# A change to a kernel

A Trainium2 kernel in raw Bass. Each change is traced through the code before it is run; then its result is given, and at the end why.

## The inputs

From the reference program:

~~~python
D_MODEL = 1024
BATCH = 1
SEQ = 256
DEPTH = 2
CTX_LEN = 256
GRID_W = 64
EPS = 1e-6
N_MOD = 9
D_FF = 2816
FNET_GROUPS = 4
FNET_GROUP_DIM = 128
FNET_DIM = FNET_GROUPS * FNET_GROUP_DIM
NA_HEADS = 8
NA_HEAD_DIM = 64
NA_DIM = NA_HEADS * NA_HEAD_DIM
NA_KH = 8
NA_KW = 16
AB_IN_DIM = FNET_DIM + 3 * NA_DIM
AB_OUT_DIM = FNET_DIM + NA_DIM
MLA_HEADS = 8
MLA_NOPE = 128
MLA_ROPE = 64
MLA_V = 128
MLA_Q_RANK = 384
MLA_KV_RANK = 128
MLA_IN_DIM = MLA_Q_RANK + MLA_KV_RANK + MLA_ROPE
ROPE_BASE = 10000.0
Q_BLOCK = 128
N_EVEN = (DEPTH + 1) // 2
N_ODD = DEPTH // 2
DEPTH_2 = 1
ATTN_GROUPS = ((128, 1), (512, 4), (2048, 16))
N_ATTN_GROUPS = 3
HEADS_PER_GROUP = 8
HEAD_DIM_A = 64
ATTN_GROUP_WIDTH = HEADS_PER_GROUP * HEAD_DIM_A
ATTN_QKV_WIDTH = N_ATTN_GROUPS * ATTN_GROUP_WIDTH
DN_HEADS = 8
DN_HEAD_DIM = 128
DN_WIDTH = DN_HEADS * DN_HEAD_DIM
CONV_WIDTH = 4
CHUNK = 64
N_EXPERT_GROUPS = 4
EXPERTS_PER_GROUP = 4
N_EXPERTS = N_EXPERT_GROUPS * EXPERTS_PER_GROUP
def setup_inputs(seed=0):
    out = dict(first_inputs(seed))
    for name, value in second_inputs(seed + 1).items():
        if name != "x":
            out[name + "_2"] = value
    return out
def setup_inputs(seed=0):
    import zlib
    import numpy as np
    out = dict(_drawn_inputs(seed))
    spreads = {}
    factors = {'norm_g': 3.672,
     'ab_rpb': 8.0,
     'mla_g_q': 8.0,
     'mla_g_kv': 8.0,
     'q_norm_2': 5.176,
     'k_norm_2': 8.0,
     'dn_out_norm_2': 2.88,
     'b_router_group_2': 5.364,
     'b_router_expert_2': 8.0,
     'norm_ple_2': 18.278}
    for name, (base, spread) in spreads.items():
        noise = np.random.default_rng([zlib.crc32(name.encode()), seed]).standard_normal(out[name].shape)
        drawn = base * np.exp(spread * noise) if base else spread * noise
        out[name] = __import__('jax').numpy.asarray(drawn.astype(out[name].dtype))
    for name, factor in factors.items():
        out[name] = (out[name] * factor).astype(out[name].dtype)
    return out
~~~

## The kernel

This version passes the check below. Parts that the changes do not touch are left out, as marked.

~~~python
from contextlib import ExitStack, contextmanager
import numpy as np
import concourse.bass as bass
from concourse import mybir
F32 = mybir.dt.float32
F32R = mybir.dt.float32r
ALU = mybir.AluOpType
ACT = mybir.ActivationFunctionType
AX = mybir.AxisListType
P = 128
D = 1024
KT = D // P
SEQ = 256
TOK = 2 * SEQ
QT = SEQ // P
# ... lines 16 to 20 left out
NEG = -1e30
# ... lines 22 to 46 left out
FIRST, COUNT, READS = {}, {}, {}
# ... lines 48 to 84 left out
def host_constants():
    i = np.arange(P)
    eye = np.eye(P)
    half = (i[:, None] // 64 == i[None, :] // 64).astype(float)
# ... lines 89 to 109 left out
    add = [np.where(o, 0.0, NEG) for o in ok]
# ... lines 111 to 113 left out
    up = np.where(i[None, :] >= i[:, None], 0.0, NEG)
# ... lines 115 to 129 left out
def chunk_maker(inputs):
# ... lines 131 to 139 left out
    def up(g, u):
# ... lines 141 to 181 left out
def host_inputs(inputs):
    f = {k: np.asarray(v) for k, v in inputs.items()}
    cols = lambda v: v.reshape(-1, P).T
# ... lines 185 to 199 left out
    bias = np.where(inside, f["ab_rpb"][0][:, ri, ci], np.float32(NEG))
    bias = bias.reshape(8, QT, P, SEQ).transpose(2, 0, 1, 3)
    tall = lambda w: w.reshape(KT, P, -1).transpose(1, 0, 2).reshape(P, -1)
    w_small = np.concatenate([tall(f["w_in_2"][0][:, 8704:8720]), tall(np.concatenate(
# ... lines 204 to 206 left out
    out.update(params=np.concatenate([params[n] for n, _ in PARAMS], 1), x_t=x, bias=bias,
               ple=feat(f["p_2"][0, 0]), w_small=w_small)
    return {k: np.ascontiguousarray(v) for k, v in out.items()}
PHASES = ["ada", "ffn0", "mixer_a", "ffn1", "ffn2", "mla", "ffn3", "final", "attn_b", "delta", "merge", "moe", "ple"]
def build_program(nc, dram, out, last_phase="ple"):
    ctx = ExitStack()
    phases = PHASES[:PHASES.index(last_phase) + 1]
    with ctx:
        def sb(name, shape, dt=F32):
            return ctx.enter_context(nc.sbuf_tensor(name, shape, dt))
        def sem(name):
            return ctx.enter_context(nc.semaphore(name))
        x = sb("x", [P, KT, TOK])
        raw = [sb(f"raw{s}", [P, UNIT]) for s in range(SLOTS)]
        whi = [sb(f"whi{s}", [P, UNIT], F32R) for s in range(SLOTS)]
        wlo = [sb(f"wlo{s}", [P, UNIT], F32R) for s in range(SLOTS)]
        H = KT * TOK
        A = FF_TILES * TOK
        h_at = nc.sbuf_base
        h_all = sb("h_all", [P, 2 * H], F32R)
        a_at = nc.sbuf_base
        a_all = sb("a_all", [P, 2 * A], F32R)
        assert h_at % 32 == 0 and a_at == h_at + 8 * H and nc.sbuf_base == a_at + 8 * A
        base = sb("base", [P, 3 * P])
        par = sb("par", [P, NPAR])
        gbuf = [sb(f"gbuf{j}", [P, TOK]) for j in range(2)]
        std = [sb(f"std{j}", [P, TOK]) for j in range(2)]
        sqb = gbuf
        small_hi, small_lo = sb("small_hi", [P, 288], F32R), sb("small_lo", [P, 288], F32R)
# ... lines 236 to 242 stand in the diff
        hwork = nc.alloc_sbuf_tensor_at("hwork", [P, 2 * H], F32, offset=h_at)
        def W(at, *shape):
            n = int(np.prod(shape))
            return view(work[:, at:at + n], shape)
        def R(at, *shape):
            n = int(np.prod(shape))
            return view(a_all[:, at:at + n], shape)
        def view(ap, shape):
            if len(shape) == 1:
                return ap
            if len(shape) == 2:
                return ap.rearrange("p (a b) -> p a b", a=shape[0])
            return ap.rearrange("p (a b c) -> p a b c", a=shape[0], b=shape[1])
        h_hi, h_lo = (view(h_all[:, j * H:(j + 1) * H], (KT, TOK)) for j in range(2))
# ... lines 257 to 263 left out
        lin = ctx.enter_context(nc.psum_tensor("lin", [P, 4, 512], F32))
# ... lines 265 to 268 left out
        units_done = sem("units_done")
        lin_read = [sem(f"lin_read{b}") for b in range(4)]
# ... lines 271 to 273 left out
        def S(name):
            if name not in made:
                made[name] = sem(name)
            return made[name]
        A_U, A_Q, A_K, A_V = (j * 2048 for j in range(4))
        A_DFT, A_BIAS, A_FV, A_P, A_PT, A_CAT = 8192, 9472, 13568, 14592, 15616, 16640
        M_CQ, M_CKV, M_KR, M_QR = 0, 768, 1280, 1792
        M_CQH, M_CQL, M_CKH, M_CKL = 2816, 3584, 4352, 4864
        M_KRR, M_QRR, M_QN, M_KN, M_V, M_P, M_PT, M_ROPE, M_O = (
            5376, 5888, 6912, 8960, 13056, 17152, 18176, 19200, 19840)
        B_QK, B_V, B_BANDS, B_P, B_PT, B_OA = 0, 6144, 9216, 10368, 11904, 13440
        OA_HI, OA_LO = 20480, 21504
        D_CV, D_Z, D_A, D_T, D_TT, D_Q1, D_AT, D_TMP = 0, 6144, 8192, 10240, 12288, 14336, 16384, 18432
        C_GATE, C_M, C_MH, C_ML, OB_HI, OB_LO = 10240, 14336, 16384, 18432, 0, 2048
        h_wide = view(hwork[:, 0:H], (KT, TOK))
        def delta_table(n):
            return h_wide[:, n // 2, SEQ + (n % 2) * P:SEQ + (n % 2 + 1) * P]
        def softmax_items(kind):
            items = []
            for h in range(8):
                half, t2 = slice(64 * (h % 2), 64 * (h % 2) + 64), h // 2
                for qt in range(QT):
                    q0 = qt * P
                    if kind == "window":
                        q, k, v = W(A_Q, 4, TOK), W(A_K, 4, TOK), W(A_V, 4, 512)
                        bias = W(A_BIAS, 8, QT * SEQ)[:, h, qt * SEQ:(qt + 1) * SEQ]
# ... lines 300 to 346 left out
        NORMS = {
            "ffn0": (0, TOK, "load"), "mixer_a": (1, TOK, "down0"), "ffn1": (2, TOK, "ab_out"),
            "ffn2": (3, TOK, "down1"), "mla": (4, TOK, "down2"), "ffn3": (5, SEQ, "mla_o"),
            "final": (6, SEQ, "down3"), "attn_b": (7, SEQ, "final"), "moe": (8, SEQ, "b_out"),
            "ple": (9, SEQ, "exp_down"),
        }
        def squares_of(phase):
            return W(4096, KT, TOK) if NORMS[phase][2] in ("ab_out", "mla_o", "b_out") else h_wide
        def norm_gain(phase, k, s):
            if phase in ("ffn0", "mixer_a", "ffn1", "ffn2", "mla", "ffn3"):
# ... lines 357 to 362 stand in the diff
            return 12 if stage.startswith("down") else 16 if stage == "exp_down" else 4
        def width(stage, j):
            return 6 * P if stage.startswith("down") and j % 3 == 2 else SIZES[stage]
        beta, alpha, minus_abs, soft, decay_rate, gate = (
            view(small[:, 32:48], (2, 8)), view(small[:, 48:64], (2, 8)), view(small[:, 64:80], (2, 8)),
            view(small[:, 80:96], (2, 8)), small[:, 96:104], view(small[:, 112:128], (2, 8)))
        cum, minus_cum, tail, grown, minus_grown = (
            view(small[:, 128:144], (2, 8)), view(small[:, 144:160], (2, 8)), small[:, 160:168],
            small[:, 168:176], small[:, 176:184])
        v_rows = view(hwork[:, H:2 * H], (KT, TOK))[:, :, SEQ:TOK]
# ... lines 373 to 379 left out
        def scalar_delta(act, group_norm):
            with act.Fori(0, 6) as i:
                for j in range(4):
                    act.wait_ge(lin_read[j], i + READS["b_conv"][j] + 1)
                    act.activation(wide(W(D_CV, 24, SEQ)[:, bass.ds(i * 4 + j, 1)]), gbuf[j % 2][:, 0:SEQ], ACT.Silu)\
                        .then_inc(S("conv_done"), 1)
            with act.Fori(0, 2) as i:
                for j in range(4):
                    act.wait_ge(units_done, i * 4 + FIRST["b_z"] + j + 1)
                    act.activation(wide(W(D_Z, 8, SEQ)[:, bass.ds(i * 4 + j, 1)]), lin[:, j, 0:SEQ], ACT.Silu)\
                        .then_inc(lin_read[j], 1)
# ... lines 391 to 410 left out
            for m in range(4 * LEVELS):
# ... lines 412 to 414 left out
                act.activation(W(D_Q1, 2, 512)[:, m % 2], lin[:, m % 2], ACT.Copy).then_inc(S("q1_read"), 1)
            act.wait_ge(S("delta_o_read"), 4)
            group_norm("delta_out")
        def vector_delta(dve, own, link, parts, begin, through, split, group_norm):
            def conv_turn(i, j):
# ... lines 420 to 425 left out
                dve.wait_ge(units_done, i * 4 + FIRST["b_conv"] + j + 1)
# ... lines 427 to 433 left out
                ins.then_inc(lin_read[j], 1)
# ... lines 435 to 450 left out
            dve.tensor_tensor(tail, pair[0][:, 1, 16:24], cum[:, 0], ALU.subtract).then_inc(S("cum_ready"), 1)
            dve.wait_ge(S("grown_ready"), 1)
            link(dve.scalar_tensor_tensor(minus_grown, grown, -1.0, beta[:, 1], ALU.mult, ALU.mult))
            for r in range(6):
                dve.wait_ge(S("turn_full"), r + 1)
                for c in range(4):
                    h, n = (2 * r + c // 2, c % 2) if r < 4 else (4 * (r - 4) + c, 0)
                    dst = v_rows[:, h, n * P:(n + 1) * P] if r < 4 else k_tail[:, h]
# ... lines 459 to 461 left out
            dve.wait_ge(S("delta_tables_in"), 16)
# ... lines 463 to 536 left out
        def vector_moe(dve, own, link):
# ... lines 538 to 540 left out
            dve.wait_ge(S("desc_in"), 16)
# ... lines 542 to 553 left out
            dve.tensor_tensor(r_exp, gl, b4(gmax), ALU.subtract).then_inc(S("router_step"), 1)
# ... lines 555 to 565 left out
            dve.tensor_tensor(e2, m2, m1, ALU.subtract).then_inc(S("router_step"), 1)
# ... lines 567 to 580 left out
        def load_unit(sp, stage, i, j):
# ... lines 582 to 587 left out
            elif FIRST[stage] < SPLIT0 or (isinstance(i, int) and u < SPLIT0 + SLOTS):
                sp.wait_ge(units_done, u - SLOTS + 1)
# ... lines 590 to 611 left out
        INNER = {"up0": 0, "up1": FF_TILES, "up2": 2 * FF_TILES, "up3": 3 * FF_TILES, "exp_up": 4 * FF_TILES}
        PHASE_STAGES = {
            "ada": ["ada"], "ffn0": ["up0", "down0"], "mixer_a": ["ab_uqk", "ab_v", "ab_out"],
            "ffn1": ["up1", "down1"], "ffn2": ["up2", "down2"],
            "mla": ["mla_in", "mla_uq", "mla_uk", "mla_uv", "mla_o"], "ffn3": ["up3", "down3"], "final": [],
            "attn_b": ["b_qk", "b_v"], "delta": ["b_conv", "b_z", ], "merge": ["b_gates", "branch_a", "branch_b", "b_out"],
            "moe": ["exp_up", "exp_down"], "ple": ["ple_gate", "ple_w"],
        }
        @block.sync
        def _(sp):
            for name, dst in (("params", par[:, :]), ("c_base", base[:, :])):
                sp.dma_start(dst, dram[name]).then_inc(S("params_in"), 16)
            sp.dma_start(x[:, :, :], dram["x_t"]).then_inc(S("x_in"), 16)
            for ph in phases:
                for stage in PHASE_STAGES[ph]:
# ... lines 627 to 650 stand in the diff
            item = [0]
            group = [0]
            squares = [0]
            def done_here(ins):
                act.wait_ge(act_own, own.inc(ins))
            def norm(ph):
                n, cols, src = NORMS[ph]
                for k in range(KT):
                    if src == "load":
# ... lines 660 to 683 stand in the diff
                    act.wait_ge(units_done, i * 4 + FIRST[stage] + j + 1)
                    act.activation(place(i * 4 + j), lin[:, b, 0:cols], func, scale=scale).then_inc(lin_read[b], 1)
                n = COUNT[stage] // 4
                if n > 1:
# ... lines 688 to 693 left out
            def ffn(stage, cols):
                with act.Fori(0, COUNT[stage] // 4) as i:
                    for j in range(2):
                        g = 2 * j
                        act.wait_ge(units_done, i * 4 + FIRST[stage] + g + 1)
                        act.wait_ge(inner_ready, i * 2 + INNER[stage] + j + 1)
                        act.activation(gbuf[j][:, 0:cols], lin[:, g, 0:cols], ACT.Silu).then_inc(lin_read[g], 1)
            def group_norm(kind):
                items = group_norms(kind)
                buf = {}
                def square(n):
                    for src in items[n][0]:
# ... lines 706 to 708 left out
                        act.activation(sqb[q % 2][:, 0:src.shape[1]], src, ACT.Square).then_inc(S("group_sq"), 1)
                        squares[0] += 1
                def root(n):
                    sources, _, inv, _ = items[n]
                    cols = sources[0].shape[1]
                    g = group[0]
                    act.wait_ge(S("group_summed"), buf[n])
# ... lines 716 to 722 stand in the diff
                for n in range(len(items) + 1):
                    if n < len(items):
                        square(n)
                        buf[n] = squares[0]
                    if n:
                        root(n - 1)
            def softmaxes(kind, p_at, pt_at, p_len):
                items = softmax_items(kind)
                N = len(items)
                for t in range(N + 1):
                    if t < N:
# ... lines 734 to 738 left out
                        act.activation(W(p_at, 2, p_len)[:, t % 2, 0:cols], pair[t % 2].rearrange("p a b -> p (a b)")[:, 0:cols],
                                       ACT.Exp, bias=small[:, 16 + n % 2:17 + n % 2], scale=scale,
                                       accum_out=small[:, 18 + n % 2:19 + n % 2]).then_inc(S("exp_ready"), 1)
                    if t:
# ... lines 743 to 746 left out
                        act.activation(W(pt_at, 2, p_len)[:, (t - 1) % 2, 0:cols],
                                       lin.rearrange("p a b -> p (a b)")[:, 0:cols], ACT.Copy)\
# ... lines 749 to 751 left out
            act.activation(cond[:, :, :], view(P_("cond"), (KT, 2)), ACT.Silu).then_inc(S("cond_ready"), 1)
            row = W(0, 2, 512)
            with act.Fori(0, 18) as i:
                for j in range(2):
                    act.wait_ge(units_done, i * 8 + 4 * j + 4)
                    act.wait_ge(S("ada_turned"), i * 2 + j + 1)
                    act.activation(row[0:2, j, :], lin[0:2, j, :], ACT.Copy).then_inc(lin_read[j], 1)
            for ph in phases:
# ... lines 760 to 763 left out
                if ph == "mixer_a":
                    copy_out("ab_uqk", TOK, lambda j: W(A_U, 12, TOK)[:, bass.ds(j, 1)].rearrange("p a t -> p (a t)"))
                    for b in range(4):
                        act.wait_ge(units_done, FIRST["ab_v"] + 4)
                        act.activation(W(A_V, 4, 512)[:, b], lin[:, b], ACT.Copy).then_inc(lin_read[b], 1)
# ... lines 769 to 775 left out
                if ph == "mla":
                    for j in range(5):
                        act.wait_ge(units_done, FIRST["mla_in"] + j + 1)
                        cols = SEQ if j < 3 else TOK
                        dst = W(M_CQ, 3, SEQ)[:, j] if j < 3 else W(M_CKV if j == 3 else M_KR, TOK)
                        act.activation(dst, lin[:, j % 4, 0:cols], ACT.Copy).then_inc(lin_read[j % 4], 1)
                    act.wait_ge(lin_read[0], READS["mla_in end"][0])
                    act.wait_ge(lin_read[3], READS["mla_in end"][3])
                    group_norm("mla")
                    for n in range(12):
                        act.wait_ge(units_done, FIRST["mla_uq"] + n // 2 + 1)
                        dst = W(M_QN, 8, SEQ)[:, n] if n < 8 else W(M_QR, 4, SEQ)[:, n - 8]
                        act.activation(dst, lin[:, n % 4, 0:SEQ], ACT.Copy).then_inc(lin_read[n % 4], 1)
                    for n in range(8):
                        act.wait_ge(units_done, FIRST["mla_uk"] + n // 4 + 1)
                        act.activation(W(M_KN, 8, TOK)[:, n], lin[:, n % 4], ACT.Copy).then_inc(lin_read[n % 4], 1)
                    for n in range(8):
                        act.wait_ge(units_done, FIRST["mla_uv"] + n // 4 + 1)
                        act.activation(W(M_V, 4, 1024)[:, n % 4, (n // 4) * 512:(n // 4 + 1) * 512], lin[:, n % 4],
                                       ACT.Copy).then_inc(lin_read[n % 4], 1)
                    softmaxes("mla", M_P, M_PT, 512)
                if ph == "attn_b":
                    copy_out("b_qk", SEQ, lambda j: W(B_QK, 24, SEQ)[:, bass.ds(j, 1)].rearrange("p a t -> p (a t)"))
                    for nb in range(3):
                        for tt in range(2):
                            b = 2 * (nb % 2) + tt
                            act.wait_ge(units_done, FIRST["b_v"] + 4 * nb + 4)
                            act.activation(W(B_V, QT, 1536)[:, tt, nb * 512:(nb + 1) * 512], lin[:, b], ACT.Copy)\
                                .then_inc(lin_read[b], 1)
# ... lines 805 to 819 left out
            act.dma_start(out, x[:, :, 0:out.shape[2]]).then_inc(S("out_done"), 16)
            act.wait_ge(S("out_done"), 16)
        @block.vector
        def _(dve):
            own = Tally(vec)
            item, group = [0], [0]
            def link(ins):
                dve.wait_ge(vec, own.inc(ins))
            def split(stage, i, j):
# ... lines 829 to 833 left out
                dve.wait_ge(units_done, u - SLOTS + 1)
# ... lines 835 to 862 left out
            def parts(hi, lo, src, sem_):
                link(dve.tensor_copy(hi, src))
                dve.tensor_tensor(lo, src, hi.bitcast(F32), ALU.subtract).then_inc(sem_, 1)
            def norm(ph):
# ... lines 867 to 892 stand in the diff
                experts = stage == "exp_up"
                dve.wait_ge(units_done, i * 4 + FIRST[stage] + j + 1)
                dve.wait_ge(lin_read[j - 1], i + READS[stage][j - 1] + 1)
                g = gbuf[p][:, 0:cols]
# ... lines 897 to 900 left out
                dve.tensor_tensor(g, g, lin[:, j, 0:cols], ALU.mult).then_inc(lin_read[j], 1)
                dve.wait_ge(lin_read[j], i + READS[stage][j] + 1)
                hi, lo = (e_hi, e_lo) if experts else (a_hi, a_lo)
                at = lambda v: (v[:, t, 0:cols] if isinstance(t, int)
                                else v[:, bass.ds(t, 1), 0:cols].rearrange("p a t -> p (a t)"))
                link(dve.tensor_copy(at(hi), g))
                dve.tensor_tensor(at(lo), g, at(hi).bitcast(F32), ALU.subtract).then_inc(inner_ready, 1)
            def ffn_up(stage, cols):
# ... lines 909 to 913 left out
                through(stage, expert_turn if stage == "exp_up" else ffn_turn)
            def add_to_x(stage, j_unit, d, b, nth, scale_of, cols):
                dve.wait_ge(units_done, j_unit + 1)
# ... lines 917 to 923 left out
                ins.then_inc(lin_read[b], 1)
# ... lines 925 to 955 left out
            def softmaxes(kind, p_at, p_len):
                items = softmax_items(kind)
                N = len(items)
                for t in range(N + 2):
                    if t < N:
# ... lines 961 to 965 left out
                        m = small[:, 16 + n % 2:17 + n % 2]
                        link(dve.tensor_reduce(m, pair[t % 2].rearrange("p a b -> p (a b)")[:, 0:cols], AX.X, ALU.max))
                        dve.tensor_scalar(m, m, -scale, None, ALU.mult).then_inc(S("max_ready"), 1)
                    if 1 <= t <= N:
                        n, cols = item[0] + t - 1, items[t - 1][1]
                        dve.wait_ge(S("exp_ready"), n + 1)
                        r = small[:, 20 + n % 2:21 + n % 2]
                        link(dve.reciprocal(r, small[:, 18 + n % 2:19 + n % 2]))
                        p = W(p_at, 2, p_len)[:, (t - 1) % 2, 0:cols]
                        dve.tensor_scalar(p, p, r, None, ALU.mult).then_inc(S("probs_ready"), 1)
                    if t >= 2:
                        n, (_, _, _, _, dst, rows) = item[0] + t - 2, items[t - 2]
                        dve.wait_ge(S("o_full"), n + 1)
# ... lines 979 to 984 stand in the diff
            dve.sem_inc(inner_ready, 2)
            dve.sem_inc(S("mods_copied"), 2)
            flat = mods.rearrange("p a b -> p (a b)")
            with dve.Fori(0, 18) as i:
# ... lines 989 to 993 left out
            link(dve.tensor_tensor(mods[:, :, :], mods[:, :, :], P_("ada_b").unsqueeze(2).broadcast_to([P, 144, 2]), ALU.add))
            for layer in range(2):
                for n, m in enumerate((1, 4, 7)):
                    r = layer * 72 + m * 8
                    g = P_("norm_g")[:, (layer * 3 + n) * 8:(layer * 3 + n) * 8 + 8].unsqueeze(2).broadcast_to([P, 8, 2])
                    link(dve.scalar_tensor_tensor(gains[:, layer * 3 + n], mods[:, r:r + 8, :], 1.0, g, ALU.add, ALU.mult))
                for m in (2, 8):
                    r = layer * 72 + m * 8
                    link(dve.tensor_scalar(mods[:, r:r + 8, :], mods[:, r:r + 8, :], 0.5, None, ALU.mult))
            for ph in phases:
                if ph.startswith("ffn"):
                    n = ph[3]
                    layer, m, cols = int(n) // 2, (2, 8)[int(n) % 2], TOK if ph != "ffn3" else SEQ
                    begin("up" + n)
                    norm(ph)
                    ffn_up("up" + n, cols)
                    begin("down" + n)
                    down("down" + n, cols, layer, m)
                if ph == "mixer_a":
# ... lines 1013 to 1018 left out
                    for b in range(4):
                        dve.wait_ge(lin_read[b], READS["ab_v end"][b])
# ... lines 1021 to 1032 left out
                if ph == "mla":
# ... lines 1034 to 1045 left out
                    dve.wait_ge(S("rope_in"), 16)
                    rope = W(M_ROPE, 640)
                    cos, sin = rope[:, P:P + SEQ], rope[:, P + SEQ:P + 2 * SEQ]
                    for b in range(4):
                        dve.wait_ge(lin_read[b], READS["mla_uq end"][b])
                    link(dve.tensor_copy(W(M_KRR, TOK)[:, SEQ:TOK], W(M_KR, TOK)[:, SEQ:TOK]))
                    for n in range(5):
                        src = W(M_QR, 4, SEQ)[:, n] if n < 4 else W(M_KR, TOK)[:, 0:SEQ]
                        dst = W(M_QRR, 4, SEQ)[:, n] if n < 4 else W(M_KRR, TOK)[:, 0:SEQ]
# ... lines 1055 to 1058 left out
                        dve.tensor_tensor(dst, dst, src, ALU.add).then_inc(S("rope_done"), 1)
# ... lines 1060 to 1066 left out
                if ph == "attn_b":
                    begin("b_qk")
                    norm(ph)
                    dve.wait_ge(S("w_small_in"), 16)
# ... lines 1071 to 1080 left out
                if ph == "merge":
# ... lines 1082 to 1084 left out
                    for b in range(4):
                        dve.wait_ge(lin_read[b], READS["b_gates end"][b])
                    for n in range(8):
# ... lines 1088 to 1091 left out
                        dve.wait_ge(units_done, FIRST["branch_a"] + n // 2 + 1)
                        dve.tensor_tensor(W(C_M, 8, SEQ)[:, n], lin[:, n % 4, 0:SEQ], W(C_GATE, 16, SEQ)[:, n], ALU.mult)\
                            .then_inc(lin_read[n % 4], 1)
                    for n in range(8):
                        if n + LOOK < 8:
                            split("branch_b", (n + LOOK) // 4, (n + LOOK) % 4)
                        dve.wait_ge(units_done, FIRST["branch_b"] + n + 1)
                        t = W(C_GATE, 16, SEQ)[:, 8 + n]
                        dve.tensor_tensor(t, lin[:, n % 4, 0:SEQ], t, ALU.mult).then_inc(lin_read[n % 4], 1)
                        dve.wait_ge(lin_read[n % 4], READS["branch_b"][n % 4] + n // 4 + 1)
                        m = W(C_M, 8, SEQ)[:, n]
                        link(dve.tensor_tensor(m, m, t, ALU.add))
                    begin("b_out")
                    parts(R(C_MH, 2048), R(C_ML, 2048), W(C_M, 2048), S("merged_ready"))
                    out_stage("b_out", SEQ)
                if ph == "moe":
                    begin("exp_up")
                    norm(ph)
                    vector_moe(dve, own, link)
                    ffn_up("exp_up", SEQ)
                    begin("exp_down")
                    down("exp_down", SEQ)
                if ph == "ple":
# ... lines 1115 to 1120 stand in the diff
                            split("ple_gate", (j + LOOK) // 4, (j + LOOK) % 4)
                    begin("ple_w")
                    for b in range(4):
                        dve.wait_ge(lin_read[b], READS["ple_gate end"][b])
                    for n in range(8):
                        dve.wait_ge(units_done, FIRST["ple_w"] + n // 4 + 1)
                        t = W(8192, 8, SEQ)[:, n]
                        dve.tensor_tensor(t, lin[:, n % 4, 0:SEQ], t, ALU.mult).then_inc(lin_read[n % 4], 1)
                        dve.wait_ge(lin_read[n % 4], READS["ple_w"][n % 4] + n // 4 + 1)
                        link(dve.tensor_tensor(x[:, n, 0:SEQ], x[:, n, 0:SEQ], t, ALU.add))
            link(dve.tensor_copy(small[:, 22:23], eps[:, :]))
            dve.sem_inc(S("x_final"), 1)
        @block.tensor
        def _(pe):
            item, group, squares = [0], [0], [0]
            def ready(stage, i, j):
                pe.wait_ge(weights_split, i * body(stage) + (FIRST[stage] + j - SPLIT0 + 1))
# ... lines 1138 to 1145 stand in the diff
                    ins = pe.matmul(out_, b, hi[n], start=False, stop=stop and n == len(cols) - 1)
                return ins
            def streamed(out_, slot, c0, c1, hi, lo, start, stop):
                a, b = whi[slot][:, c0:c1], wlo[slot][:, c0:c1]
                pe.matmul(out_, hi, a, start=start, stop=False)
                pe.matmul(out_, hi, b, start=False, stop=False)
                return pe.matmul(out_, lo, a, start=False, stop=stop)
            def norm(ph):
                n, cols, _ = NORMS[ph]
                for k in range(KT):
# ... lines 1156 to 1166 stand in the diff
                        for j in range(4):
                            one(i, j)
                else:
                    for i in range(n):
                        for j in range(4):
                            one(i, j)
                return n, rest
# ... lines 1174 to 1181 stand in the diff
                with pe.Fori(0, 2) as i:
                    for d in range(4):
                        bank_free(down_, d, i)
                        for j in range(per):
                            slot = ready(down_, i, d * per + j)
                            ks = list(range(8 * j, min(total, 8 * j + 8)))
                            if d == 0:
# ... lines 1189 to 1195 stand in the diff
                    g = group[0]
                    cols = sources[0].shape[1]
                    if g >= 2:
                        pe.wait_ge(S("group_std"), g - 1)
# ... lines 1200 to 1206 left out
            def softmaxes(kind, p_at, pt_at, p_len):
                items = softmax_items(kind)
                N = len(items)
                for t in range(N + 2):
                    if t < N:
# ... lines 1212 to 1217 left out
                        for q, (a, b, lhs, rhs) in enumerate(ops):
                            new = a // 512 not in seen
                            seen.add(a // 512)
# ... lines 1221 to 1257 left out
            with pe.Fori(0, 18) as i:
                for j in range(2):
                    bank_free("ada", j, i)
                    for q in range(4):
                        u = 4 * j + q
                        pe.wait_ge(raw_loaded[q], (i * 2 + j + 1) * 16)
                        for kk in range(2):
                            ins = pe.matmul(lin[0:2, j, :], cond[:, 2 * q + kk, :], raw[q][:, kk * 512:(kk + 1) * 512],
                                            start=q + kk == 0, stop=q + kk == 4)
                        ins.then_inc(units_done, 1)
                for j in range(2):
                    pe.wait_ge(lin_read[j], i + READS["ada"][j] + 1)
# ... lines 1270 to 1274 left out
            for ph in phases:
                if ph in NORMS:
                    norm(ph)
                if ph.startswith("ffn"):
# ... lines 1279 to 1286 stand in the diff
                            if j == 0:
                                bank_free("ab_v", tt, 0)
                            for kk in range(2):
                                k = 2 * j + kk
                                t = slice(tt * P, (tt + 1) * P)
                                ins = streamed(lin[:, tt], slot, kk * 512, kk * 512 + 512, h_hi[:, k, t], h_lo[:, k, t],
                                               k == 0, k == KT - 1)
                        ins.then_inc(units_done, 1)
                    for b in range(4):
                        pe.wait_ge(lin_read[b], READS["ab_v end"][b])
                    pe.wait_ge(S("dft_in"), 16)
                    dft = W(A_DFT, 1280)
# ... lines 1299 to 1320 left out
                    pe.wait_ge(S("bias_in"), 16)
                    pe.wait_ge(S("na_q_ready"), 1)
                    pe.wait_ge(S("dft_outer_read"), 8)
                    softmaxes("window", A_P, A_PT, 512)
                    softmaxes("context", A_P, A_PT, 512)
# ... lines 1326 to 1337 stand in the diff
                    cq = [[R(at, 3, SEQ)[:, k] for k in range(3)] for at in (M_CQH, M_CQL)]
                    for j in range(6):
                        slot = ready("mla_uq", 0, j)
                        for half in range(2):
                            n = 2 * j + half
                            bank_free("mla_uq", n % 4, n // 4)
                            ins = stationary(lin[:, n % 4, 0:SEQ], slot, range(3 * half, 3 * half + 3), cq[0], cq[1], True, True)
                        ins.then_inc(units_done, 1)
                    ck = [R(at, TOK) for at in (M_CKH, M_CKL)]
                    for n in range(8):
                        if n % 4 == 0:
                            slot = ready("mla_uk", 0, n // 4)
                        bank_free("mla_uk", n % 4, n // 4)
                        ins = stationary(lin[:, n % 4], slot, [n % 4], [ck[0]], [ck[1]], True, True)
                        if n % 4 == 3:
                            ins.then_inc(units_done, 1)
                    for n in range(8):
                        if n % 4 == 0:
                            slot = ready("mla_uv", 0, n // 4)
                        bank_free("mla_uv", n % 4, n // 4)
                        t = slice((n % 4) * P, (n % 4 + 1) * P)
                        ins = streamed(lin[:, n % 4], slot, 0, 512, ck[0][:, t], ck[1][:, t], True, True)
                        if n % 4 == 3:
                            ins.then_inc(units_done, 1)
                    pe.wait_ge(S("rope_in"), 16)
                    for b in range(4):
                        pe.wait_ge(lin_read[b], READS["mla_uv end"][b])
                    for n in range(5):
# ... lines 1366 to 1368 left out
                        pe.matmul(pair[0][:, n % 2, 0:SEQ], W(M_ROPE, 640)[:, 0:P], src, start=True, stop=True)\
                            .then_inc(S("rotated"), 1)
                    pe.wait_ge(S("rope_done"), 5)
                    softmaxes("mla", M_P, M_PT, 512)
# ... lines 1373 to 1380 stand in the diff
                            for tt in range(QT):
                                b = 2 * (nb % 2) + tt
                                if j == 0:
                                    bank_free("b_v", b, nb // 2)
                                for kk in range(2):
                                    k = 2 * j + kk
                                    t = slice(tt * P, (tt + 1) * P)
                                    ins = streamed(lin[:, b], slot, kk * 512, kk * 512 + 512, h_hi[:, k, t], h_lo[:, k, t],
                                                   k == 0, k == KT - 1)
                            ins.then_inc(units_done, 1)
                    group_norm("qk")
                    pe.wait_ge(S("group_done"), 14)
                    pe.wait_ge(S("bands_in"), 16)
                    for b in range(4):
                        pe.wait_ge(lin_read[b], READS["b_v end"][b])
                    softmaxes("banded", B_P, B_PT, 768)
                if ph == "delta":
                    pe.wait_ge(S("oa_ready"), 1)
                    panels("b_conv", tiles(h_hi, SEQ), tiles(h_lo, SEQ))
                    panels("b_z", tiles(h_hi, SEQ), tiles(h_lo, SEQ))
# ... lines 1401 to 1404 left out
                    pe.wait_ge(S("delta_tables_in"), 16)
# ... lines 1406 to 1461 left out
                    for s_ in range(8):
# ... lines 1463 to 1465 left out
                        for c in range(4):
# ... lines 1467 to 1469 left out
                            ins = pe.matmul(lin[:, 2 * (step % 2) + hb, c * P:(c + 1) * P], lhs, rhs, start=True, stop=True)
# ... lines 1471 to 1481 left out
                if ph == "merge":
                    panels("b_gates", tiles(h_hi, SEQ), tiles(h_lo, SEQ))
                    for n in range(8):
                        if n % 2 == 0:
                            slot = ready("branch_a", 0, n // 2)
                        bank_free("branch_a", n % 4, n // 4)
                        oa = [[R(at, 4, SEQ)[:, k] for k in range(4)] for at in (OA_HI, OA_LO)]
                        ins = stationary(lin[:, n % 4, 0:SEQ], slot, range(4 * (n % 2), 4 * (n % 2) + 4), oa[0], oa[1], True, True)
                        if n % 2:
                            ins.then_inc(units_done, 1)
                    pe.wait_ge(S("ob_ready"), 1)
                    panels("branch_b", tiles(R(OB_HI, 8, SEQ), SEQ), tiles(R(OB_LO, 8, SEQ), SEQ))
# ... lines 1494 to 1500 stand in the diff
                        if j >= 2:
                            pe.wait_ge(S("comb_read"), j - 1)
                        for e in (2 * j, 2 * j + 1):
                            for tt in range(QT):
                                at = (e % 2) * SEQ + tt * P
                                ins = pe.matmul(pair[1][:, j % 2, at:at + P], combine[:, tt, e:e + 1].to_broadcast([P, P]), ident,
                                                start=True, stop=True)
# ... lines 1508 to 1515 stand in the diff
                        if n % 4 == 0:
                            slot = ready("ple_w", 0, n // 4)
                        bank_free("ple_w", n % 4, n // 4)
                        ins = stationary(lin[:, n % 4, 0:SEQ], slot, range(2 * (n % 4), 2 * (n % 4) + 2), pl[0], pl[1], True, True)
                        if n % 4 == 3:
                            ins.then_inc(units_done, 1)
    return nc
def kernel(**inputs):
# ... lines 1524 to 1527 left out
    dram = {n: nc.dram_tensor(n, a.shape, mybir.dt.from_np(a.dtype), kind="ExternalInput").ap() for n, a in arrays.items()}
    out = nc.dram_tensor("out", (P, KT, SEQ), F32, kind="ExternalOutput").ap()
    build_program(nc, dram, out)
# ... lines 1531 to 1533 left out
~~~

## The check

Each version is built for the chip and then run in the instruction-level simulator with its race detector on. The run must end, and the outputs must be finite and agree with the reference within bounds. A version can fail by a data race, a semaphore race, a deadlock, NaN or inf, wrong values, a read of memory that it has not written, or a refusal by the build. The simulator fills memory that was never written with NaN and refuses most reads of bytes that still belong to an earlier tile. The race detector takes semaphore waits and drains, with what follows from them, as order. Queue order serves between TensorE's matmuls and transposes, except in the row-tile case below; on another engine it does not order a compute instruction's write after an earlier compute instruction's read, whatever the distance. It also counts as data races, when nothing orders them, two engines on one PSUM bank and 32-partition quadrant, reads included; two matmuls from different row tiles of one tiling mode into one bank and quadrant; and two Pool instructions in which different Q7 cores both read or both write the same 16 partitions, the cores being counted from each operand's start partition. A wait on an engine's compute instruction covers its earlier compute instructions. Most reads of SBUF or PSUM bytes last written under another tensor's name are refused, padding included.

## Change 1, to the kernel above

~~~diff
--- before.py
+++ after.py
@@ -236,7 +236,7 @@
         mods = sb("mods", [P, 2 * N_MOD * KT, 2])
         gains = sb("gains", [P, 6, KT, 2])
         cond = sb("cond", [P, KT, 2])
-        eps = sb("eps", [P, 1])
+        eps, zero = sb("eps", [P, 1]), sb("zero", [P, 1])
         small = sb("small", [P, 512])
         ident, ones, half_ones = base[:, 0:P], base[:, P:2 * P], base[:, 2 * P:3 * P]
         work = nc.alloc_sbuf_tensor_at("work", [P, 2 * A], F32, offset=a_at)
@@ -357,6 +357,8 @@
                 return gains[:, NORMS[phase][0], k, s:s + 1]
             name = {"final": "final_g", "attn_b": "norm_mix", "moe": "norm_ffn", "ple": "norm_ple"}[phase]
             return P_(name)[:, k:k + 1]
+        def norm_shift(n, k, s):
+            return mod(n // 3, (0, 3, 6)[n % 3], k, s) if n < 6 else zero[:, :]
         def mod(layer, m, k, s):
             return mods[:, layer * 72 + m * 8 + k, s:s + 1]
         def body(stage):
@@ -627,24 +629,25 @@
                     load_stage(sp, stage)
         @block.gpsimd
         def _(pool):
-            if "mixer_a" in phases:
-                pool.wait_ge(lin_read[3], READS["down0 end"][3])
-                pool.dma_start(W(A_DFT, 1280), dram["c_dft"]).then_inc(S("dft_in"), 16)
-                pool.dma_start(W(A_BIAS, 4096), dram["bias"].rearrange("p a b c -> p (a b c)")).then_inc(S("bias_in"), 16)
-            if "mla" in phases:
-                pool.wait_ge(lin_read[3], READS["down2 end"][3])
-                pool.dma_start(W(M_ROPE, 640), dram["c_rope"]).then_inc(S("rope_in"), 16)
-            if "attn_b" in phases:
-                pool.wait_ge(lin_read[3], READS["down3 end"][3])
-                pool.dma_start(W(B_BANDS, 1152), dram["c_bands"]).then_inc(S("bands_in"), 16)
-                pool.dma_start(W(OA_HI, 288), dram["w_small"]).then_inc(S("w_small_in"), 16)
-                pool.wait_ge(S("h_ready"), 2 * 7 + 1)
-                pool.dma_start(h_wide[:, 0:5, SEQ:TOK], dram["c_delta"].rearrange("p (a b) -> p a b", a=5))\
-                    .then_inc(S("delta_tables_in"), 16)
-                pool.dma_start(small[:, 0:4], dram["c_desc"]).then_inc(S("desc_in"), 16)
-            if "ple" in phases:
-                pool.wait_ge(lin_read[3], READS["exp_down end"][3])
-                pool.dma_start(W(20480, QT, SEQ), dram["ple"]).then_inc(S("ple_in"), 16)
+            for ph in phases:
+                if ph == "mixer_a":
+                    pool.wait_ge(lin_read[3], READS["down0 end"][3])
+                    pool.dma_start(W(A_DFT, 1280), dram["c_dft"]).then_inc(S("dft_in"), 16)
+                    pool.dma_start(W(A_BIAS, 4096), dram["bias"].rearrange("p a b c -> p (a b c)")).then_inc(S("bias_in"), 16)
+                if ph == "mla":
+                    pool.wait_ge(lin_read[3], READS["down2 end"][3])
+                    pool.dma_start(W(M_ROPE, 640), dram["c_rope"]).then_inc(S("rope_in"), 16)
+                if ph == "attn_b":
+                    pool.wait_ge(lin_read[3], READS["down3 end"][3])
+                    pool.dma_start(W(B_BANDS, 1152), dram["c_bands"]).then_inc(S("bands_in"), 16)
+                    pool.dma_start(W(OA_HI, 288), dram["w_small"]).then_inc(S("w_small_in"), 16)
+                    pool.dma_start(small[:, 0:4], dram["c_desc"]).then_inc(S("desc_in"), 16)
+                if ph == "ple":
+                    pool.wait_ge(lin_read[3], READS["exp_down end"][3])
+                    pool.dma_start(W(20480, QT, SEQ), dram["ple"]).then_inc(S("ple_in"), 16)
+                    pool.wait_ge(S("h_ready"), 8 * 7 + 1)
+                    pool.dma_start(h_wide[:, 0:5, SEQ:TOK], dram["c_delta"].rearrange("p (a b) -> p a b", a=5))\
+                        .then_inc(S("delta_tables_in"), 16)
         @block.scalar
         def _(act):
             own = Tally(act_own)
@@ -660,24 +663,20 @@
                         if k == 0:
                             act.wait_ge(S("x_in"), 16)
                     elif src == "final":
-                        if k % 4 == 0:
-                            act.wait_ge(S("h_ready"), 2 * 6 + k // 4 + 1)
+                        act.wait_ge(S("h_ready"), 8 * 6 + k + 1)
                     else:
                         act.wait_ge(lin_read[k % 4], READS[src][k % 4] + k // 4 + 1)
                     act.activation(squares_of(ph)[:, k, 0:cols], x[:, k, 0:cols], ACT.Square).then_inc(S("sq_ready"), 1)
                 act.wait_ge(S("sums_done"), n + 1)
                 act.activation(std[0][:, 0:cols], norm_bank[:, 0:cols], ACT.Sqrt, scale=1 / D, bias=eps[:, :])\
                     .then_inc(S("std_ready"), 1)
-                if n < 6:
-                    layer, m = n // 3, (0, 3, 6)[n % 3]
-                    for k in range(KT):
-                        if k % 4 == 0:
-                            act.wait_ge(S("h_scaled"), 2 * n + k // 4 + 1)
-                        for s in range(cols // SEQ):
-                            v = W(0, KT, TOK)[:, k, s * SEQ:(s + 1) * SEQ]
-                            ins = act.activation(v, v, ACT.Identity, bias=mod(layer, m, k, s))
-                        if k % 4 == 3:
-                            ins.then_inc(S("h_shifted"), 1)
+                for k in range(KT if ph != "final" else 0):
+                    act.wait_ge(S("h_scaled"), 8 * n + k + 1 - (8 if n > 6 else 0))
+                    for s in range(cols // SEQ):
+                        t = slice(s * SEQ, (s + 1) * SEQ)
+                        ins = act.activation(h_hi[:, k, t], W(0, KT, TOK)[:, k, t], ACT.Identity,
+                                             bias=norm_shift(n, k, s))
+                    ins.then_inc(S("h_hi_ready"), 1)
             def copy_out(stage, cols, place, func=ACT.Copy, scale=1.0, wait=None):
                 def one(i, j):
                     b = j % 4
@@ -716,7 +715,7 @@
                     if g >= 2:
                         act.wait_ge(S("group_done"), g - 1)
                     else:
-                        act.wait_ge(S("h_ready"), 2 * NORMS["mla"][0] + 2)
+                        act.wait_ge(S("h_ready"), 8 * NORMS["mla"][0] + 8)
                     act.activation(std[g % 2][:, 0:cols], pair[1][:, g % 2, 0:cols], ACT.Sqrt, scale=inv, bias=eps[:, :])\
                         .then_inc(S("group_std"), 1)
                     group[0] += 1
@@ -867,26 +866,22 @@
                 n, cols, _ = NORMS[ph]
                 dve.wait_ge(S("std_ready"), n + 1)
                 link(dve.reciprocal(std[1][:, 0:cols], std[0][:, 0:cols]))
-                for half in range(2):
-                    for k in range(4 * half, 4 * half + 4):
+                for t in range(KT + 2 if ph != "final" else KT):
+                    if t < KT:
                         for s in range(cols // SEQ):
-                            t = slice(s * SEQ, (s + 1) * SEQ)
-                            dst = x[:, k, t] if ph == "final" else W(0, KT, TOK)[:, k, t]
-                            ins = dve.scalar_tensor_tensor(dst, x[:, k, t], norm_gain(ph, k, s), std[1][:, t],
+                            c = slice(s * SEQ, (s + 1) * SEQ)
+                            dst = x[:, t, c] if ph == "final" else W(0, KT, TOK)[:, t, c]
+                            ins = dve.scalar_tensor_tensor(dst, x[:, t, c], norm_gain(ph, t, s), std[1][:, c],
                                                            ALU.mult, ALU.mult)
-                    if ph == "final":
+                        ins.then_inc(S("h_ready" if ph == "final" else "h_scaled"), 1)
+                    if t >= 2 and ph != "final":
+                        k = t - 2
+                        dve.wait_ge(S("h_hi_ready"), 8 * n + k + 1 - (8 if n > 6 else 0))
+                        for s in range(cols // SEQ):
+                            c = slice(s * SEQ, (s + 1) * SEQ)
+                            ins = dve.scalar_tensor_tensor(h_lo[:, k, c], W(0, KT, TOK)[:, k, c], norm_shift(n, k, s),
+                                                           h_hi[:, k, c].bitcast(F32), ALU.add, ALU.subtract)
                         ins.then_inc(S("h_ready"), 1)
-                    elif n < 6:
-                        ins.then_inc(S("h_scaled"), 1)
-                    else:
-                        link(ins)
-                if ph == "final":
-                    return
-                for half in range(2):
-                    k = slice(4 * half, 4 * half + 4)
-                    if n < 6:
-                        dve.wait_ge(S("h_shifted"), 2 * n + half + 1)
-                    parts(h_hi[:, k, 0:cols], h_lo[:, k, 0:cols], W(0, KT, TOK)[:, k, 0:cols], S("h_ready"))
             def inner(stage, cols, i, j):
                 p = j // 2
                 t = i * 2 + p
@@ -979,6 +974,7 @@
                         dve.tensor_copy(dst, lin[rows, 2 + (t - 2) % 2, 0:P]).then_inc(S("o_read"), 1)
                 item[0] += N
                 dve.wait_ge(S("o_read"), item[0])
+            dve.memset(zero[:, :], 0.0)
             link(dve.memset(eps[:, :], EPS))
             for b in range(4):
                 dve.sem_inc(lin_read[b], 1)
@@ -1115,6 +1111,7 @@
                     begin("ple_gate")
                     norm(ph)
                     dve.wait_ge(S("ple_in"), 16)
+                    dve.wait_ge(S("h_ready"), 8 * NORMS[ph][0] + 8)
                     parts(R(0, 512), R(512, 512), W(20480, 512), S("ple_split"))
                     for j in range(8):
                         if j + LOOK < 8:
@@ -1138,8 +1135,10 @@
                 return (FIRST[stage] + j) % SLOTS
             def bank_free(stage, b, nth):
                 pe.wait_ge(lin_read[b], nth + READS[stage][b])
-            def stationary(out_, slot, cols, hi, lo, start, stop):
+            def stationary(out_, slot, cols, hi, lo, start, stop, norm_of=None):
                 for n, c in enumerate(cols):
+                    if norm_of:
+                        pe.wait_ge(S("h_ready"), 8 * NORMS[norm_of][0] + n + 1)
                     a, b = whi[slot][:, c * P:(c + 1) * P], wlo[slot][:, c * P:(c + 1) * P]
                     pe.matmul(out_, a, hi[n], start=start and n == 0, stop=False)
                     pe.matmul(out_, a, lo[n], start=False, stop=False)
@@ -1156,11 +1155,12 @@
                     pe.wait_ge(S("sq_ready"), n * KT + k + 1)
                     ins = pe.matmul(norm_bank[:, 0:cols], ones, squares_of(ph)[:, k, 0:cols], start=k == 0, stop=k == KT - 1)
                 ins.then_inc(S("sums_done"), 1)
-            def panels(stage, hi, lo):
+            def panels(stage, hi, lo, norm_of=None):
                 def one(i, j):
                     slot = ready(stage, i, j)
                     bank_free(stage, j % 4, i)
-                    stationary(lin[:, j % 4, 0:hi[0].shape[1]], slot, range(KT), hi, lo, True, True).then_inc(units_done, 1)
+                    stationary(lin[:, j % 4, 0:hi[0].shape[1]], slot, range(KT), hi, lo, True, True,
+                               norm_of if j == 0 else None).then_inc(units_done, 1)
                 n, rest = divmod(COUNT[stage], 4)
                 if n > 1:
                     with pe.Fori(0, n) as i:
@@ -1174,8 +1174,7 @@
             def tiles(v, cols):
                 return [v[:, k, 0:cols] for k in range(KT)]
             def ffn(up, down_, cols):
-                pe.wait_ge(S("h_ready"), H_READY[up])
-                panels(up, tiles(h_hi, cols), tiles(h_lo, cols))
+                panels(up, tiles(h_hi, cols), tiles(h_lo, cols), NORM_OF[up])
                 hi, lo = (e_hi, e_lo) if up == "exp_up" else (a_hi, a_lo)
                 total = EXP_TILES if up == "exp_up" else FF_TILES
                 per = COUNT[down_] // KT
@@ -1189,7 +1188,7 @@
                                 pe.wait_ge(inner_ready, INNER[up] + ks[-1] + 1 + 2)
                             stationary(lin[:, d, 0:cols], slot, range(len(ks)), [hi[:, k, 0:cols] for k in ks],
                                        [lo[:, k, 0:cols] for k in ks], j == 0, j == per - 1).then_inc(units_done, 1)
-            H_READY = {"up0": 2, "up1": 6, "up2": 8, "up3": 12, "exp_up": 18}
+            NORM_OF = {"up0": "ffn0", "up1": "ffn1", "up2": "ffn2", "up3": "ffn3", "exp_up": "moe"}
             def group_norm(kind):
                 items = group_norms(kind)
                 for sources, mat, _, _ in items:
@@ -1279,8 +1278,7 @@
                     n = ph[3]
                     ffn("up" + n, "down" + n, SEQ if n == "3" else TOK)
                 if ph == "mixer_a":
-                    pe.wait_ge(S("h_ready"), 4)
-                    panels("ab_uqk", tiles(h_hi, TOK), tiles(h_lo, TOK))
+                    panels("ab_uqk", tiles(h_hi, TOK), tiles(h_lo, TOK), ph)
                     for j in range(4):
                         slot = ready("ab_v", 0, j)
                         for tt in range(4):
@@ -1326,12 +1324,12 @@
                     pe.wait_ge(S("cat_ready"), 2)
                     panels("ab_out", tiles(h_hi, TOK), tiles(h_lo, TOK))
                 if ph == "mla":
-                    pe.wait_ge(S("h_ready"), 10)
                     for j in range(5):
                         cols = SEQ if j < 3 else TOK
                         slot = ready("mla_in", 0, j)
                         bank_free("mla_in", j % 4, j // 4)
-                        stationary(lin[:, j % 4, 0:cols], slot, range(KT), tiles(h_hi, cols), tiles(h_lo, cols), True, True)\
+                        stationary(lin[:, j % 4, 0:cols], slot, range(KT), tiles(h_hi, cols), tiles(h_lo, cols), True, True,
+                                   ph if j == 0 else None)\
                             .then_inc(units_done, 1)
                     group_norm("mla")
                     pe.wait_ge(S("latents_ready"), 2)
@@ -1373,8 +1371,7 @@
                     pe.wait_ge(S("cat_ready"), 4)
                     panels("mla_o", tiles(h_hi, SEQ), tiles(h_lo, SEQ))
                 if ph == "attn_b":
-                    pe.wait_ge(S("h_ready"), 16)
-                    panels("b_qk", tiles(h_hi, SEQ), tiles(h_lo, SEQ))
+                    panels("b_qk", tiles(h_hi, SEQ), tiles(h_lo, SEQ), ph)
                     for nb in range(3):
                         for j in range(4):
                             slot = ready("b_v", 0, 4 * nb + j)
@@ -1494,7 +1491,7 @@
                     pe.wait_ge(S("merged_ready"), 1)
                     panels("b_out", tiles(R(C_MH, 8, SEQ), SEQ), tiles(R(C_ML, 8, SEQ), SEQ))
                 if ph == "moe":
-                    pe.wait_ge(S("h_ready"), 18)
+                    pe.wait_ge(S("h_ready"), 8 * NORMS[ph][0] + 8)
                     small_product(pair[0][:, 0], 8 * 16, 20, S("logits_full"))
                     pe.wait_ge(S("combine_ready"), 1)
                     for j in range(8):
@@ -1508,8 +1505,7 @@
                         ins.then_inc(S("comb_full"), 1)
                     ffn("exp_up", "exp_down", SEQ)
                 if ph == "ple":
-                    pe.wait_ge(S("h_ready"), 20)
-                    panels("ple_gate", tiles(h_hi, SEQ), tiles(h_lo, SEQ))
+                    panels("ple_gate", tiles(h_hi, SEQ), tiles(h_lo, SEQ), ph)
                     pe.wait_ge(S("ple_split"), 1)
                     pl = [[R(at, 2, SEQ)[:, k] for k in range(2)] for at in (0, 512)]
                     for n in range(8):
~~~

### Trace

1. The hunks, in order:
   - Allocation: adds `zero` `[P, 1]`, 4 bytes per partition.
   - Helpers: adds `norm_shift`, which gives a `mods` column for n < 6 and `zero` otherwise.
   - Pool: rewrites three `if ... in phases` blocks as a phase loop. The `c_delta` DMA into `h_wide[:, 0:5, SEQ:TOK]` and its `h_ready` wait change place.
   - Scalar norm: waits per k on `h_scaled`, writes `h_hi` directly, increments `h_hi_ready`.
   - Scalar `root`: threshold becomes `8 * 4 + 8`.
   - Vector norm: steps over k, with `h_lo` two behind.
   - Vector start: memset of `zero`.
   - Vector ple: a wait on `h_ready`.
   - Tensor: `stationary` and `panels` take `norm_of`; ffn, mixer_a, mla, attn_b, moe and ple replace their `h_ready` waits.

2. Is `zero` written before it is read, and legal as an operand? `dve.memset(zero[:, :], 0.0)` stands just before `link(dve.memset(eps[:, :], EPS))`. The linked wait on the second covers the first for DVE. ACT first uses `zero` at n = 7, after `h_scaled` increments from much later DVE instructions. It is a `[P, 1]` fp32 SBUF operand, which the Trainium skill allows as a per-partition scalar on VectorE and as a bias on ScalarE. Closed.

3. Do the `h_scaled` and `h_hi_ready` counts match? Norms 0 to 5 add 8 each. `final` (n = 6) adds none, since its increments go to `h_ready` and ACT runs `range(0)`.
   - n = 0, k = 0: the wait is 1.
   - n = 5, k = 7: 48.
   - n = 7, k = 0: 56 + 1 - 8 = 49, the first increment of that norm.
   - n = 9, k = 7: 72 + 8 - 8 = 72, and nine norms of 8 give 72.

   The counts agree.

4. Do the `h_ready` counts match? Every norm adds 8: the non-final ones through `h_lo`, `final` through x. ACT in attn_b waits `8 * 6 + k + 1`, so 49 to 56, which is `final`'s share. PE waits are `8 * NORMS[..][0] + n + 1`: up0 has 1 to 8, exp_up 65 to 72, ple_gate 73 to 80. The moe wait is 72 and ple's DVE wait 80. Inside the `pe.Fori` the thresholds are constant and monotone, so repeated trips pass. Closed.

5. Can the DVE norm stall on itself? At t = 2 it has issued scaled columns 0, 1 and 2, then waits for `h_hi_ready` of k = 0. ACT needs only `h_scaled` of k = 0. At t = 9 it waits for k = 7, scaled at t = 7. No cycle here. The `h_lo` read of W follows its DVE write, with order through ACT's wait on that write and DVE's wait on ACT.

6. Does ACT's write of `h_hi` meet the squares that lie in `h_wide`, the same bytes? The squares are read by the norm matmuls, and `sums_done` is incremented on the last. ACT waits `sums_done` of n + 1 before the root and then writes. The preceding phase's PE reads of `h_hi` stand earlier on the PE queue, so the same wait covers them. Closed. `h_lo` is written by DVE after `std_ready`, which follows `sums_done`.

7. Could W be overwritten while `h_lo` is still being formed? The ffn's first `a_hi` write needs `units_done` of its first unit. That unit's stationary call waits through all eight `h_ready` values, and each of those is incremented on the DVE instruction that reads W. `copy_out` into A_U or B_QK has the same chain. Closed.

8. The Pool stream is the remaining place. Formerly the attn_b block issued, in order, `c_bands`, `w_small`, then `pool.wait_ge(S("h_ready"), 2 * 7 + 1)` and the `c_delta` DMA with `.then_inc(S("delta_tables_in"), 16)`. Now the attn_b branch holds `c_bands`, `w_small` and `c_desc`. The `c_delta` DMA stands under `if ph == "ple":`, after `pool.wait_ge(lin_read[3], READS["exp_down end"][3])` and the `ple` DMA. Question: who needs `delta_tables_in` before that?

9. The order of `PHASES` is attn_b, delta, merge, moe, ple. In delta, DVE has `dve.wait_ge(S("delta_tables_in"), 16)` inside `vector_delta`, and PE has `pe.wait_ge(S("delta_tables_in"), 16)` under `if ph == "delta":`. The printed lines show no other DMA that increments this semaphore, and the removed line was the earlier issuer.

10. Follow the values. At PE's delta wait `delta_tables_in` is 0, so PE stops before its later delta steps, and before all of merge and moe. `exp_down` matmuls are issued by PE through `ffn("exp_up", "exp_down", SEQ)` in moe, and the corresponding `lin_read[3]` increments come from DVE's `down("exp_down", SEQ)`, also after delta. So `lin_read[3]` cannot reach `READS["exp_down end"][3]`, Pool never gets past its first ple wait, and the `c_delta` DMA is never issued. The cycle is Pool waits DVE and PE, and both wait Pool. No schedule avoids it, because each sequencer runs its waits in program order.

11. Could the phase loop be entered with ple earlier? `phases` is a prefix of `PHASES` and the kernel's call uses the default `last_phase="ple"`, so all phases are present and ple comes last. The wait `8 * 7 + 1` would be met in attn_b, but it stands behind the unmet one.

12. Remaining places: `c_desc` into `small[:, 0:4]` now goes out without the `h_ready` wait. The printed softmax, router and delta lines use columns 16 and up; any users of columns 0 to 3 before moe would lie in lines left out, so nothing is shown against it. `norm_of` reaches mla_in only at j = 0, and later units follow on the PE queue.

13. Weighing: the norm pipelining closes on every count checked. The moved `c_delta` transfer makes a circular wait that is certain on every schedule, reached in the delta phase. No earlier fault appears on the printed lines. The forecast is that the run stops in delta with PE waiting on `delta_tables_in` and Pool on `lin_read[3]`.

Verdict before the run: it deadlocks (chance of passing: 3 in 100).

### Result

The version deadlocked.

~~~text
DeadlockException: Deadlock detected!
simulate(): machine quiescent with 56 timeline(s) still parked — deadlock:
  core 0 I-12013: parked on SemWait { wait: SyncWait { sync_type: semaphore, id: 123, ant_name: Some("delta_tables_in"), wait_mode: sem_ge_imm, wait_value: Some(16), wait_reg: None }, receive_overhead_ns: 29 }
  core 
~~~

## Trying a fix

Steps 8 to 10 found this fault. The message's I-12013 waits for `delta_tables_in` to reach 16, still short because the `c_delta` DMA stands under `ple`, behind `READS["exp_down end"][3]`. The message is cut before the other parked timelines. The issue must return to `attn_b`.

~~~diff
--- before.py
+++ after.py
@@ -642,11 +642,11 @@
                     pool.dma_start(W(B_BANDS, 1152), dram["c_bands"]).then_inc(S("bands_in"), 16)
                     pool.dma_start(W(OA_HI, 288), dram["w_small"]).then_inc(S("w_small_in"), 16)
+                    pool.wait_ge(S("h_ready"), 8 * 7 + 1)
+                    pool.dma_start(h_wide[:, 0:5, SEQ:TOK], dram["c_delta"].rearrange("p (a b) -> p a b", a=5))\
+                        .then_inc(S("delta_tables_in"), 16)
                     pool.dma_start(small[:, 0:4], dram["c_desc"]).then_inc(S("desc_in"), 16)
                 if ph == "ple":
                     pool.wait_ge(lin_read[3], READS["exp_down end"][3])
                     pool.dma_start(W(20480, QT, SEQ), dram["ple"]).then_inc(S("ple_in"), 16)
-                    pool.wait_ge(S("h_ready"), 8 * 7 + 1)
-                    pool.dma_start(h_wide[:, 0:5, SEQ:TOK], dram["c_delta"].rearrange("p (a b) -> p a b", a=5))\
-                        .then_inc(S("delta_tables_in"), 16)
         @block.scalar
         def _(act):
~~~

Count 57 is the first `h_lo` column of the `attn_b` norm, which needs nothing from Pool's later DMAs, so `delta_tables_in` reaches 16 before delta. That count also follows `sums_done`, hence the mla matmuls that read columns `SEQ:TOK`; later norms touch only `0:SEQ`. The moved wait also restores the order before `c_desc`. The remaining risk is a race or stale read in delta, merge, moe or ple, which the deadlock hid, chiefly in left-out lines. Chance of passing: 86 in 100.

The patched version passed the check.

The pass confirms that DVE and PE get past their delta waits, and that the norms hold with the table load issued in `attn_b`; the patched version was not run on a chip. The patch cures the cycle and keeps the per-column norms and the phase loop. It gives up the freer issue of `c_desc`, which again waits for count 57; the cycle did not call for that.

## Why change 1 failed

The deciding rule comes from the code: each queue meets its waits in program order, and here they form a cycle. Before the change, the transfer stood in Pool's attn_b block, behind waits on down0, down2, down3 and the attn_b norm, all of which come before delta. The Trainium skill's page on debugging hangs lists an unsatisfiable set of semaphore waits as a cause, so a chip would hang as well (not run).

The trace in hindsight. Steps 8 to 10 decided it. Recounted, the thresholds hold: `h_scaled` 49 for n = 7, `h_ready` 65 to 72 for exp_up and 73 to 80 for ple_gate.

Step 1 miscounts: the Pool hunk rewrites four `if ... in phases` blocks (mixer_a, mla, attn_b and ple), not three. Step 10's place for the `exp_down` increments rests partly on left-out lines of `down`. Step 12's claim that the printed router lines use columns 16 and up is not shown: they use names such as `r_exp` and `e2`, whose definitions are left out. The doubt in step 12 about `c_desc` is not settled by the patched version, since it puts the `h_ready` wait back in front of it.

To carry over. When a change moves a DMA to another place in an engine's stream, list the waits now ahead of it and check that none needs work that comes after a consumer of that DMA's semaphore.
